# A change to a kernel

A Trainium2 kernel in raw Bass. Each change is traced through the code before it is run; then its result is given, and at the end why.

## The inputs

From the reference program:

~~~python
D_MODEL = 1024
BATCH = 1
SEQ = 256
DEPTH = 1
CHUNK = 64
Q_BLOCK = 128
SB_HEADS = 8
SB_HEAD_DIM = 64
DA_HEADS = 4
DA_HEAD_DIM = 64
SB_WIDTH = SB_HEADS * SB_HEAD_DIM
DA_WIDTH = DA_HEADS * 2 * DA_HEAD_DIM
IN_WIDTH = 3 * SB_WIDTH + 3 * DA_WIDTH
N_BRANCH = 2
ROPE_THETA = 500000.0
ROPE_DIM = DA_HEAD_DIM // 4
D_FF = ((8 * D_MODEL // 3 + 255) // 256) * 256
EPS = 1e-6
NEG_INF = -1e30
DEPTH_2 = 2
N_A = DEPTH_2 // 2
N_B = DEPTH_2 - N_A
RMS_EPS = 1e-6
FOX_HEADS = 16
FOX_HEAD_DIM = D_MODEL // FOX_HEADS
FOX_WIDTH = FOX_HEADS * FOX_HEAD_DIM
MLA_HEADS = 16
MLA_NOPE = 64
MLA_ROPE = 32
MLA_V = 64
KV_RANK = 4 * MLA_V
Q_RANK = 12 * MLA_V
ROPE_THETA_2 = 10000.0
D_FF_2 = ((8 * D_MODEL // 3 + 255) // 256) * 256
_drawn_inputs = setup_inputs
def setup_inputs(seed=0):
    out = dict(first_inputs(seed))
    for name, value in second_inputs(seed + 1).items():
        if name != "x":
            out[name + "_2"] = value
    return out
def setup_inputs(seed=0):
    import zlib
    import numpy as np
    out = dict(_drawn_inputs(seed))
    spreads = {}
    factors = {'g_q': 4.433,
     'g_k': 5.702,
     'lam_q1': 8.0,
     'lam_k2': 2.751,
     'g_sub': 4.644,
     'b_gate': 8.0,
     'g_ffn': 3.568,
     'attn_norm_2': 6.24,
     'ffn_norm_2': 3.477,
     'kv_norm_2': 8.0,
     'ckv_norm_2': 8.0,
     'cq_norm_2': 8.0,
     'final_norm_2': 2.785}
    for name, (base, spread) in spreads.items():
        noise = np.random.default_rng([zlib.crc32(name.encode()), seed]).standard_normal(out[name].shape)
        drawn = base * np.exp(spread * noise) if base else spread * noise
        out[name] = __import__('jax').numpy.asarray(drawn.astype(out[name].dtype))
    for name, factor in factors.items():
        out[name] = (out[name] * factor).astype(out[name].dtype)
    return out
~~~

## The kernel

This version passes the check below. Parts that the changes do not touch are left out, as marked.

~~~python
from contextlib import ExitStack
import numpy as np
import concourse.bass as bass
from concourse import mybir
P = 128
TOK = 256
D = 1024
NC = D // P
DFF = ((8 * D // 3 + 255) // 256) * 256
NG = DFF // 256
SLAB = 1024
SLOTS = 6
# ... lines 13 to 15 left out
HEADS = 16
# ... lines 17 to 19 left out
SB, DA, GATE, BRANCH, WOUT, FFN1 = 0, 12, 24, 40, 48, 56
# ... lines 21 to 28 left out
GAP = UV + 2
# ... lines 30 to 37 left out
V_GQ = 88
V_GK = 89
# ... lines 40 to 43 left out
V_END = V_WF + 128
C_ID = 0
C_ONES = 128
C_PAIR = 256
# ... lines 48 to 55 left out
C_COLS = 2304
C_END = 2307
# ... lines 58 to 64 left out
def trunk(nc, xT_d, slab_d, vec_d, con_d, pos_d, out_d):
    f32, f32r, i32 = mybir.dt.float32, mybir.dt.float32r, mybir.dt.int32
    ALU, ACT = mybir.AluOpType, mybir.ActivationFunctionType
    with ExitStack() as ctx:
        def sb(name, shape, dt=f32):
            return ctx.enter_context(nc.sbuf_tensor(name, shape, dt))
        def sem(name):
            return ctx.enter_context(nc.semaphore(name))
# ... lines 73 to 78 left out
        arena = sb("arena", [P, 10240])
        arena_r = sb("arena_r", [P, 8192], f32r)
        vec = sb("vec", [P, V_END])
        con = sb("con", [P, C_END])
# ... lines 83 to 86 left out
        sq = sb("sq", [P, 2 * TOK])
# ... lines 88 to 93 left out
        soft_s = sb("soft_s", [P, 2, 384])
        soft_p = sb("soft_p", [P, 2, 384])
        soft_t = sb("soft_t", [P, 2, 384])
        tmp = sb("tmp", [P, 6, TOK])
        small = sb("small", [P, 64])
        bank = [ctx.enter_context(nc.psum_tensor(f"bank{i}", [P, 512], f32)) for i in range(8)]
        def span(t, a, n):
            return t[:, a:a + n]
        def chunks(t, a, n):
            return t[:, a:a + n * TOK].rearrange("p (c t) -> p c t", t=TOK)
        sb_q, sb_k = chunks(arena, 0, 4), chunks(arena, 1024, 4)
        sb_v = span(arena, 2048, 1024).rearrange("p (t n) -> p t n", t=2)
        da_q, da_k = chunks(arena, 3072, 4), chunks(arena, 4096, 4)
        da_v = span(arena, 5120, 1024).rearrange("p (t n) -> p t n", t=2)
        gates = chunks(arena, 6144, 16)
        fox_q, fox_k = chunks(arena, 0, 8), chunks(arena, 2048, 8)
        fox_v = span(arena, 4096, 2048).rearrange("p (t n) -> p t n", t=2)
        mla_q, mla_k = chunks(arena, 0, 16), chunks(arena, 4096, 16)
        mla_v = span(arena, 8192, 2048).rearrange("p (t n) -> p t n", t=2)
        eps_v = span(arena, 8192, TOK)
        k_rope = span(arena, 3840, TOK)
        low = chunks(arena, 9216, 4)
# ... lines 116 to 119 left out
        sp_hi, sp_lo = (span(arena_r, at, 1024).rearrange("p (e n) -> p e n", e=2) for at in (4096, 5120))
        tri = span(arena_r, 6144, 2 * P)
        pick = sb("pick", [P, HEADS], f32r)
        decay = span(arena_r, 6144, 384)
        cq_hi, cq_lo = chunks(arena_r, 0, 6), chunks(arena_r, 1536, 6)
        ckv_hi, ckv_lo = chunks(arena_r, 3072, 2), chunks(arena_r, 3584, 2)
        b_hi, b_lo = chunks(arena_r, 4096, 8), chunks(arena_r, 6144, 8)
        mo_hi, mo_lo = b_hi, b_lo
        wf = span(vec, V_WF, 128).rearrange("p (k h) -> p k h", h=HEADS)
        wf_split = sb("wf_split", [P, NC, 32], f32r)
        wf_hi, wf_lo = wf_split[:, :, 0:16], wf_split[:, :, 16:32]
# ... lines 131 to 138 stand in the diff
        in_vec, in_con, in_pos, out_done = (sem(n) for n in ("in_vec", "in_con", "in_pos", "out_done"))
        loaded = [sem(f"loaded{i}") for i in range(SLOTS)]
        hi_made, lo_made, slab_done = sem("hi_made"), sem("lo_made"), sem("slab_done")
        x_ready, ahi_ready, alo_ready = sem("x_ready"), sem("ahi_ready"), sem("alo_ready")
        bhi_ready, blo_ready = sem("bhi_ready"), sem("blo_ready")
        sum_done, r_ready, col_done, col_ready = sem("sum_done"), sem("r_ready"), sem("col_done"), sem("col_ready")
        qk_taken, v_taken = sem("qk_taken"), sem("v_taken")
        z_done, z_log, z_masked, incl_done, a_exp, a_masked, sbo_done, sbo_hi, sbo_lo = (
# ... lines 147 to 154 stand in the diff
            dn_ready, do_hi, do_lo = (
                sem(n) for n in ("ds_done", "ds_taken", "ds_exp", "dp_ready", "dt_done", "dt_taken", "do_done",
                                 "do_taken", "dms_done", "dr_ready", "dn_ready", "do_hi", "do_lo"))
        mix_ready, mhi_ready, mlo_ready = sem("mix_ready"), sem("mhi_ready"), sem("mlo_ready")
        acc_done = sem("acc_done")
        low_taken, gu_taken, gu_scaled, silu_ready, up_taken, ff_made, ffhi_ready, fflo_ready = (
            sem(n) for n in ("low_taken", "gu_taken", "gu_scaled", "silu_ready", "up_taken", "ff_made", "ffhi_ready",
                             "fflo_ready"))
        wf_ready, wfhi_ready, f_done, f_abs, f_log, f_ready, c_done, pick_ready, chi_ready, decay_ready = (
            sem(n) for n in ("wf_ready", "wfhi_ready", "f_done", "f_abs", "f_log", "f_ready", "c_done", "pick_ready",
                             "chi_ready", "decay_ready"))
        s_done, s_taken, p_exp, p_ready, t_done, t_taken, o_done, o_hi, o_lo = (
            sem(n) for n in ("s_done", "s_taken", "p_exp", "p_ready", "t_done", "t_taken", "o_done", "o_hi", "o_lo"))
        epsv_ready, latms_ready, lathi_ready, latlo_ready, latsum_done, latr_ready, latcol_done, latcol_ready = (
            sem(n) for n in ("epsv_ready", "latms_ready", "lathi_ready", "latlo_ready", "latsum_done", "latr_ready", "latcol_done",
                             "latcol_ready"))
        uq_rotated, uq_nope, uk_taken, uv_taken, rope_ready, krope_ready = (
            sem(n) for n in ("uq_rotated", "uq_nope", "uk_taken", "uv_taken", "rope_ready",
                             "krope_ready"))
        uq_rope = [sem(f"uq_rope{i}") for i in range(8)]
        fin_made = sem("fin_made")
        trig_arg, trig_ready = sem("trig_arg"), sem("trig_ready")
        out_ready, fin_squared, fin_added, fin_gained = (sem(n) for n in ("out_ready", "fin_squared", "fin_added", "fin_gained"))
        sq_made, sq_added, sq_first = sem("sq_made"), sem("sq_added"), sem("sq_first")
        silu_scaled = sem("silu_scaled")
        pick_clear, f_raw, f_turned = sem("pick_clear"), sem("f_raw"), sem("f_turned")
        swap_clear, sine_signed = sem("swap_clear"), sem("sine_signed")
        tri_made, pad_clear, sp_high, sp_low = (sem(n) for n in ("tri_made", "pad_clear", "sp_high", "sp_low"))
        dve_step, act_step = sem("dve_step"), sem("act_step")
        def latent(i):
            if i < 6:
                return span(vec, V_CQ + i, 1), cq_hi[:, i, :], cq_lo[:, i, :]
            return span(vec, V_CKV + i - 6, 1), ckv_hi[:, i - 6, :], ckv_lo[:, i - 6, :]
        def lat_bank(i):
            return half((4, 0, 1, 2)[i % 4], 0)
        def gain(m, c):
            return span(vec, V_GAIN + 8 * m + c, 1)
# ... lines 192 to 205 left out
                return bank[3 if 2 * k < MLA_ROWS else 4]
            return bank[6]
        GATE_BANK = (4, 2)
        def branch(s):
# ... lines 210 to 221 stand in the diff
            return (UQ - 3 + 3 * int(step[1]) if step[1] != "0" else G0) + "RAB".index(step[0])
        UQ_STEP = {uq_slab(kind + g): kind + g for g in "0123" for kind in "RAB"}
        def uq_raw(step):
            at = uq_slab("R" + step[1]) % SLOTS
            raw = stage[:, at:at + 3, :].rearrange("p s n -> p (s n)").rearrange("p (h b c) -> p h b c", b=6, c=P)
# ... lines 227 to 237 left out
        def uq_turned(g):
            return [tmp[:, 2 * (g % 2) + i, :] for i in range(2)]
        def add_index(m):
            return 7 * m + (6 if m > 4 else 0)
        outT, gained, squared = chunks(arena, 0, 8), chunks(arena, 2048, 8), chunks(arena, 4096, 8)
# ... lines 243 to 245 left out
        def _(sp):
            for n in range(SLOTS):
                sp.dma_start(stage[:, n, :], slab_d[n]).then_inc(loaded[n], 16)
                if n == 0:
                    sp.dma_start(vec[:, :], vec_d).then_inc(in_vec, 16)
                    for i in range(4):
                        sp.dma_start(xT[:, 2 * i:2 * i + 2, :], xT_d[:, 2 * i:2 * i + 2, :]).then_inc(in_x[i], 16)
                if n == 4:
                    sp.dma_start(con[:, :], con_d).then_inc(in_con, 16)
                    sp.dma_start(pos[:, :], pos_d).then_inc(in_pos, 16)
            def load(n, at):
                m = n - SLOTS
                sp.wait_ge(lo_made, (uq_slab("B" + UQ_STEP[m][1]) if m in UQ_STEP else m) + 1)
                if n == GAP:
                    sp.dma_start(stage[:, n % SLOTS, 0:8], slab_d[at, :, 0:8]).then_inc(loaded[n % SLOTS], 16)
                else:
                    sp.dma_start(stage[:, n % SLOTS, :], slab_d[at]).then_inc(loaded[n % SLOTS], 16)
            def rotary_rows(g):
                sp.wait_ge(uq_rotated, g + 1)
                if g == 3:
                    sp.wait_ge(krope_ready, 16)
                for j in range(4):
                    for rows, t in zip((slice(64, 96), slice(96, 128)), uq_turned(g)):
                        sp.dma_start(mla_q[rows, 4 * g + j, :], t[32 * j:32 * j + 32, :]
                                     ).then_inc(uq_rope[2 * g + j // 2], 16)
            def ffn_loads(base, first=0):
                for n in range(base, base + 5):
                    load(n, n - first)
                with sp.Fori(0, NG - 1) as i:
                    for c, shift in enumerate((1, 1, -2, 0, 0, 0)):
                        n = base + 5 + c
                        sp.wait_ge(lo_made, i * SLOTS + (n + 1 - SLOTS))
                        sp.dma_start(stage[:, n % SLOTS, :],
# ... lines 279 to 298 stand in the diff
            for n in range(FOXO, FFN2):
                load(n, n)
            ffn_loads(FFN2)
            for n in range(FFN2 + 6 * NG, FFN3):
                load(n, n + (0 if n < G0 else 4 if n < UK else -3 if n < GAP else -1))
                if n - UQ in (2, 8, 11, 14):
                    rotary_rows((2, 8, 11, 14).index(n - UQ))
            ffn_loads(FFN3, 1)
            for i, (c, count) in enumerate(OUT_PARTS[:-1]):
                sp.wait_ge(out_ready, i + 1)
                sp.dma_start(out_d[:, c:c + count, :], outT[:, c:c + count, :]).then_inc(out_done, 16)
            sp.wait_ge(out_done, 16 * len(OUT_PARTS))
        @block.tensor
        def _(pe):
            def mm(out, lhsT, rhs, start):
                return nc.tensor.matmul(out, lhsT, rhs, start=start, stop=True, skip_group_check=True)
# ... lines 315 to 358 left out
            def last_rows(n, xs, hi_ready, lo_ready, head=4):
# ... lines 360 to 366 left out
                for c in range(head):
# ... lines 368 to 370 left out
                for c in range(head):
# ... lines 372 to 374 left out
                for c in range(head):
                    ended(c, mm(acc(c), w_hi[:, s1, c * P:c * P + P], x_lo, False))
                for c in range(head, NC):
# ... lines 378 to 386 left out
            def norm_cols(source, ready, count, out, done):
                pe.wait_ge(ready, count)
                for t in range(2):
                    last = mm(out[:, t:t + 1], source[0:1, t * P:(t + 1) * P], con[0:1, C_ONES:C_ONES + 1], True)
                last.then_inc(done, 1)
            def qkv_slab(J, c, n, m):
                slot = n % SLOTS
                if c < 4:
                    if J:
                        pe.wait_ge(qk_taken, 4 * J + c - 3)
# ... lines 397 to 399 left out
                    elif J != 4 or c != 1:
                        column_slab(n, slot, qk_half(J, c))
                    return
                pe.wait_ge(lo_made, n + 1)
# ... lines 404 to 410 stand in the diff
                        x = (slice(None), 4 * (c - 4) + k, slice(t * P, t * P + P))
                        last = by_tokens(w_hi[:, slot, w], w_lo[:, slot, w], half(V_BANK, t), a_hi[x], a_lo[x],
                                         c == 4 and k == 0 and t == 0)
                last.then_inc(slab_done, 1)
            def sb_scores(c):
                pe.wait_ge(qk_taken, 8)
# ... lines 417 to 438 left out
            def pair_values(v, c, out, done):
                at = [(v[:, :, (2 * c + e) * 64:(2 * c + e + 1) * 64], out[64 * e:64 * e + 64, :]) for e in range(2)]
                for e, (w, o) in enumerate(at):
                    mm(o[:, 0:TOK], w[:, 0, :], soft_t[:, e, 0:256], True)
                for e, (w, o) in enumerate(at):
                    mm(o[:, P:TOK], w[:, 1, :], soft_t[:, e, 256:384], False).then_inc(done, 1)
            def sb_values(c):
                pe.wait_ge(v_taken, 2)
                pe.wait_ge(a_masked, 2 * c + 2)
# ... lines 448 to 460 stand in the diff
                    pe.wait_ge(ds_taken, h)
                for e in range(2):
                    r = slice(64 * e, 64 * e + 64)
                    mm(bank[6 + e][:, 0:128], da_q[r, h, 0:P], da_k[r, h, 0:P], True)
# ... lines 465 to 470 left out
            def da_turn(h):
# ... lines 472 to 474 left out
                turn(soft_p[:, 0, :], bank[0]).then_inc(dt_done, 1)
# ... lines 476 to 483 left out
            def da_out_sum(h):
                pe.wait_ge(do_taken, h + 1)
                mm(half(1, 0), ones, sq[:, 0:TOK], True).then_inc(dms_done, 1)
            TILES = ((slice(0, 128), slice(0, P), slice(0, P)), (slice(128, 384), slice(P, TOK), slice(0, TOK)))
            def fox_scores(k):
                pe.wait_ge(qk_taken, 16 + 2 * (k + 1))
# ... lines 490 to 514 left out
            def turned(g):
# ... lines 516 to 518 left out
                turn(soft_p[:, g % 2, :], bank[7]).then_inc(t_done, 1)
# ... lines 520 to 621 left out
            for c in range(16):
# ... lines 623 to 625 left out
                else:
                    pe.wait_ge(qk_taken, 16)
# ... lines 628 to 631 left out
            for s in range(8):
# ... lines 633 to 636 left out
                if s == 1:
                    pe.wait_ge(ds_taken, 4)
# ... lines 639 to 784 left out
        def _(act):
            steps = [0]
            def chain(ins):
                steps[0] += 1
                ins.then_inc(act_step, 1)
                act.wait_ge(act_step, steps[0])
# ... lines 791 to 793 left out
            def next_hi(n):
                m = n + SLOTS
                if m < NSLAB:
# ... lines 797 to 804 left out
                    else:
                        cols = (slice(None), m % SLOTS, slice(0, 8 if m == GAP else SLAB))
                        hi, raw = w_hi[cols], stage[cols]
                    nc.scalar.activation(hi, raw, ACT.Copy).then_inc(hi_made, 1)
            def inverse_rms(out, sums, count):
                chain(nc.scalar.activation(out, sums, ACT.Ln, scale=1.0 / count, bias=eps[0:out.shape[0], :]))
                return nc.scalar.activation(out, out, ACT.Exp, scale=-0.5)
# ... lines 812 to 817 left out
            def square(x, index):
                if index >= 2:
                    act.wait_ge(sq_added, index - 1)
                nc.scalar.activation(sq[:, (index % 2) * TOK:(index % 2 + 1) * TOK], x, ACT.Square
                                     ).then_inc(sq_made, 1)
            def squares(m, chunks_):
                for c in chunks_:
                    if c == 0:
                        nc.scalar.activation(sumsq[:, :], xT[:, c, :], ACT.Square).then_inc(sq_first, 1)
                    else:
                        square(xT[:, c, :], add_index(m) + c - 1)
            def norm_start(m):
                for c in range(NC):
                    act.wait_ge(x_ready, 8 * (m - 1) + c + 1)
                    nc.scalar.activation(a_hi[:, c, :], xT[:, c, :], ACT.Copy, scale=gain(m, c)
                                         ).then_inc(ahi_ready, 1)
                    squares(m, (c,))
            def norm_end(m):
                act.wait_ge(sum_done, m + 1)
                inverse_rms(rB[:, :], half(7, 0), D).then_inc(r_ready, 1)
            def v_out(J, v, n):
# ... lines 839 to 841 left out
                for t in range(2):
                    last = nc.scalar.activation(v[:, t, j * TOK:(j + 1) * TOK], half(V_BANK, t), ACT.Copy,
                                                scale=r_col[:, t:t + 1])
                last.then_inc(v_taken, 1)
            def latent_split(i):
# ... lines 847 to 850 left out
                if i in (0, 6):
                    nc.scalar.activation(sumsq[:, :], raw, ACT.Square).then_inc(sq_first, 1)
                else:
                    square(raw, add_index(5) - 6 + (i - 1 if i < 6 else 5))
                nc.scalar.activation(hi, raw, ACT.Copy, scale=g).then_inc(lathi_ready, 1)
            def sb_log(c):
                for e in range(2):
                    act.wait_ge(z_done, 2 * c + e + 1)
                    t = soft_s[:, e, :]
                    chain(nc.scalar.activation(t, bank[6 + e][:, 0:384], ACT.Abs))
                    log1p_exp(t, -1.0).then_inc(z_log, 1)
            def sb_high(c):
                for e in range(2):
# ... lines 864 to 866 left out
                    nc.scalar.activation(sp_hi[:, e, 0:384], soft_p[:, e, :], ACT.Copy).then_inc(sp_high, 1)
            def sb_exp(c):
                for e in range(2):
                    act.wait_ge(incl_done, 2 * c + e + 1)
                    nc.scalar.activation(soft_t[:, e, :], bank[6 + e][:, 0:384], ACT.Exp).then_inc(a_exp, 1)
            def sb_out(c):
                act.wait_ge(sbo_done, 2 * c + 2)
                nc.scalar.activation(oa_hi[:, c, :], half(5, 0), ACT.Copy).then_inc(sbo_hi, 1)
            def da_exp(h):
                act.wait_ge(ds_taken, h + 1)
# ... lines 877 to 883 stand in the diff
                act.wait_ge(dt_done, h + 1)
                nc.scalar.activation(soft_t[:, h % 2, :], bank[0][:, 0:384], ACT.Copy).then_inc(dt_taken, 1)
            def da_squares(h):
                act.wait_ge(do_done, h + 1)
                nc.scalar.activation(o_raw[:, h % 2, :], half(5, 0), ACT.Copy)
                nc.scalar.activation(sq[:, 0:TOK], half(5, 0), ACT.Square).then_inc(do_taken, 1)
# ... lines 890 to 896 stand in the diff
                nc.scalar.activation(ob_hi[:, h, :], tmp[:, 5, :], ACT.Copy).then_inc(do_hi, 1)
            def exps(g):
                act.wait_ge(s_taken, g + 1)
                for t, cols in enumerate((slice(0, 128), slice(128, 384))):
                    i = 2 * (g % 2) + t
                    last = nc.scalar.activation(soft_p[:, g % 2, cols], soft_s[:, g % 2, cols], ACT.Exp,
                                                scale=0.125 if g < HEADS else rq_col[:, t:t + 1],
                                                bias=s_neg[:, i:i + 1], accum_out=s_sum[:, i:i + 1])
# ... lines 905 to 911 left out
            def attend(n):
                for at, steps_ in ((SB_AT, {3: sb_out, 2: sb_exp, 0: sb_log}),
                                   (DA_AT, {5: da_out, 4: da_out_norm, 3: da_squares, 2: da_turned, 0: da_exp})):
                    for lag, step in steps_.items():
                        if n - lag in at:
                            step(at[n - lag])
# ... lines 918 to 949 left out
            def silu(q, p, scaled, count):
                act.wait_ge(scaled, count)
                nc.scalar.activation(tmp[:, 2 + p, :], tmp[:, p, :], ACT.Silu).then_inc(silu_ready, 1)
            def ff_high(q, p):
                act.wait_ge(ff_made, q + 1)
                nc.scalar.activation(ff_hi[:, p, :], tmp[:, 4 + p, :], ACT.Copy).then_inc(ffhi_ready, 1)
# ... lines 956 to 958 left out
            def ffn_first(f, base):
                q = 22 * f
                for c in range(5):
                    n = base + c
                    if c == 1:
                        norm_end(2 * f + 1)
                        nc.scalar.preload_act_table_set("silu_and_others")
                        if f == 0:
                            act.wait_ge(trig_arg, 1)
                            nc.scalar.activation(q_cos[:, :], soft_s[:, 0, 0:TOK], ACT.Sin).then_inc(trig_ready, 1)
                            nc.scalar.activation(q_sin[:, :], soft_s[:, 1, 0:TOK], ACT.Sin).then_inc(trig_ready, 1)
# ... lines 970 to 1009 left out
            for c in range(NC):
                if c % 2 == 0:
                    act.wait_ge(in_x[c // 2], 16)
                nc.scalar.activation(a_hi[:, c, :], xT[:, c, :], ACT.Copy, scale=gain(0, c)).then_inc(ahi_ready, 1)
# ... lines 1014 to 1017 left out
            for n in range(DA):
                if n == 0:
                    act.wait_ge(in_con, 16)
                    norm_end(0)
# ... lines 1022 to 1043 stand in the diff
                    nc.scalar.activation(lam_exp, lam_sum, ACT.Exp).then_inc(lamx_ready, 1)
                if n - 1 in SB_AT:
                    sb_high(SB_AT[n - 1])
                if n % 6 == 5:
                    v_out(n // 6, da_v, n)
                next_hi(n)
                attend(n)
            def gates_out(c):
                act.wait_ge(g_scaled, c + 2)
                x = gates[:, c:c + 2, :]
                chain(log1p_exp(x, -1.0))
                nc.scalar.activation(x, x, ACT.Exp, scale=-1.0).then_inc(g_ready, 2)
# ... lines 1056 to 1069 stand in the diff
                attend(BRANCH + s)
                next_hi(BRANCH + s)
                j, side = branch(s)
                if side:
                    act.wait_ge(mix_ready, j + 1)
# ... lines 1075 to 1105 left out
            for i in range(9):
                n = DQ + i
                if i < 4:
                    for c in (2 * i, 2 * i + 1):
                        nc.scalar.activation(b_hi[:, c, :], xT[:, c, :], ACT.Copy, scale=gain(7, c)
# ... lines 1111 to 1161 left out
            for c in range(NC):
                act.wait_ge(x_ready, 8 * 5 + c + 1)
                nc.scalar.activation(squared[:, c, :], xT[:, c, :], ACT.Square).then_inc(fin_squared, 1)
                for i in {5: (0,), 7: (6, 7)}.get(c, ()):
                    nc.scalar.activation(gained[:, i, :], xT[:, i, :], ACT.Copy, scale=gain(6, i)).then_inc(fin_made, 1)
# ... lines 1167 to 1171 left out
        def _(dve):
            steps = [0]
            def chain(ins):
                steps[0] += 1
                ins.then_inc(dve_step, 1)
                dve.wait_ge(dve_step, steps[0])
            def times(out, a, b):
                return nc.vector.tensor_tensor(out, a, b, ALU.mult)
# ... lines 1180 to 1186 left out
            def next_lo(n):
                m = n + SLOTS - LAG
                if m < NSLAB:
# ... lines 1190 to 1193 left out
                    else:
                        cols = (slice(None), m % SLOTS, slice(0, 8 if m == GAP else SLAB))
# ... lines 1196 to 1217 left out
            def column(count, at):
                dve.wait_ge(col_done, count)
                nc.vector.tensor_copy(r_col[:, :], at).then_inc(col_ready, 1)
            def qk_out(J, c, n):
# ... lines 1222 to 1227 left out
                if c < 2 and J < 2:
                    nc.vector.scalar_tensor_tensor(q[:, chunk, :], src, 0.125, rB[:, :], ALU.mult, ALU.mult
                                                   ).then_inc(qk_taken, 1)
                else:
                    times((q, k)[of][:, chunk, :], src, rB[:, :]).then_inc(qk_taken, 1)
            def sb_softplus(c):
                for e in range(2):
                    dve.wait_ge(z_log, 2 * c + e + 1)
                    chain(nc.vector.scalar_tensor_tensor(soft_p[:, e, :], bank[6 + e][:, 0:384], 0.0,
                                                         soft_s[:, e, :], ALU.max, ALU.add))
                    own = soft_p[:, e, :].rearrange("p (b t) -> p b t", t=P)[:, 0:3:2, :]
                    below = con[:, C_TRI:C_TRI + P].unsqueeze(1).to_broadcast([P, 2, P])
                    nc.vector.scalar_tensor_tensor(own, below, 1.0, own, ALU.add, ALU.mult).then_inc(z_masked, 1)
                for e in range(2):
                    dve.wait_ge(sp_high, 2 * c + e + 1)
                    minus_hi(sp_lo[:, e, 0:384], soft_p[:, e, :], sp_hi[:, e, 0:384]).then_inc(sp_low, 1)
# ... lines 1244 to 1246 left out
            def masked_max(i, b, mask, s, cols):
                return nc.vector.tensor_tensor_reduce(
                    out=s[:, cols], in0=b[:, cols], in1=con[:, mask + cols.start:mask + cols.stop], scale=1.0,
                    scalar=-3.0e38, op0=ALU.add, op1=ALU.max, accum_out=s_max[:, i:i + 1])
            TILES = (slice(0, 128), slice(128, 384))
            def da_max(h):
                dve.wait_ge(ds_done, h + 1)
                if h:
                    dve.wait_ge(ds_exp, h)
                for e in range(2):
# ... lines 1257 to 1263 stand in the diff
                nc.vector.tensor_scalar(s_inv[:, 4:6], s_inv[:, 2:4], neg_lam, None, ALU.mult)
                for t, cols in enumerate(TILES):
                    last = nc.vector.tensor_scalar(soft_p[:, 0, cols], soft_p[:, 0, cols], s_inv[:, t:t + 1], None,
                                                   ALU.mult)
                chain(last)
                for t, cols in enumerate(TILES):
                    last = nc.vector.scalar_tensor_tensor(soft_p[:, 0, cols], soft_p[:, 1, cols],
                                                          s_inv[:, 4 + t:5 + t], soft_p[:, 0, cols], ALU.mult,
                                                          ALU.add)
                last.then_inc(dp_ready, 1)
            def da_out(h):
# ... lines 1275 to 1277 left out
                nc.vector.scalar_tensor_tensor(tmp[:, 5, :], o_raw[:, h % 2, :], g_sub, tmp[:, 4, :], ALU.mult, ALU.mult
                                               ).then_inc(dn_ready, 1)
            def da_out_low(h):
                dve.wait_ge(do_hi, h + 1)
                minus_hi(ob_lo[:, h, :], tmp[:, 5, :], ob_hi[:, h, :]).then_inc(do_lo, 1)
            def maxima(g):
# ... lines 1284 to 1287 left out
                for t, cols in enumerate(TILES):
                    last = masked_max(i + t, soft_bank(g), C_MCAUSAL, soft_s[:, g % 2, :], cols)
                chain(last)
                if g < HEADS:
                    nc.vector.tensor_scalar(s_neg[:, i:i + 2], s_max[:, i:i + 2], -0.125, None, ALU.mult
                                            ).then_inc(s_taken, 1)
                else:
                    times(s_neg[:, i:i + 2], s_max[:, i:i + 2], rq_neg).then_inc(s_taken, 1)
            def probs(g):
                i = 2 * (g % 2)
                dve.wait_ge(p_exp, g + 1)
                chain(nc.vector.reciprocal(s_inv[:, i:i + 2], s_sum[:, i:i + 2]))
                for t, cols in enumerate(TILES):
                    last = nc.vector.tensor_scalar(soft_p[:, g % 2, cols], soft_p[:, g % 2, cols],
                                                   s_inv[:, i + t:i + t + 1], None, ALU.mult)
# ... lines 1303 to 1307 left out
            def attend_first(n):
                for at, step, lag in ((SB_AT, sb_softplus, 1), (DA_AT, da_out_low, 6)):
                    if n - lag in at:
                        step(at[n - lag])
# ... lines 1312 to 1315 left out
            def attend(n):
                for at, step, lag in ((SB_AT, sb_out, 3), (DA_AT, da_out, 5), (DA_AT, da_probs, 1), (DA_AT, da_max, 0)):
# ... lines 1318 to 1350 left out
            def gate(q, p, lows):
                both_halves(tmp[:, p, :], 4 + 2 * p, p, lows + 1).then_inc(gu_taken, 1)
                dve.wait_ge(gu_taken, q + 1)
                times(tmp[:, p, :], tmp[:, p, :], rB[:, :]).then_inc(gu_scaled, 1)
            def plain_gate(n, q):
                dve.wait_ge(slab_done, n + 1)
                times(tmp[:, 0, :], half(4, 0), rB[:, :]).then_inc(gu_taken, 1)
            def silu_out(q, p):
                dve.wait_ge(silu_ready, q + 1)
                times(tmp[:, p, :], tmp[:, 2 + p, :], rB[:, :]).then_inc(silu_scaled, 1)
            def up(q, p, lows, ups):
                both_halves(tmp[:, 4 + p, :], 5 + 2 * p, 2 + p, lows + 2).then_inc(up_taken, 1)
                dve.wait_ge(up_taken, ups + 1)
                dve.wait_ge(silu_scaled, q + 1)
                times(tmp[:, 4 + p, :], tmp[:, 4 + p, :], tmp[:, p, :]).then_inc(ff_made, 1)
# ... lines 1366 to 1370 left out
            def ff_low(q, p):
                dve.wait_ge(ffhi_ready, q + 1)
                minus_hi(ff_lo[:, p, :], tmp[:, 4 + p, :], ff_hi[:, p, :]).then_inc(fflo_ready, 1)
# ... lines 1374 to 1422 left out
            for e in range(2):
                q, k = (span(vec, V_LAM + 128 * e + 64 * i, 64) for i in range(2))
                last = nc.vector.tensor_tensor_reduce(out=forget[:, 0:64] if e else tmp[:, 4, 0:64], in0=q, in1=k, scale=1.0,
                                                      scalar=0.0, op0=ALU.mult, op1=ALU.add,
                                                      accum_out=lam_sum[:, e:e + 1])
            last.then_inc(lam_ready, 1)
            nc.vector.tensor_scalar(g_sub, span(vec, V_GSUB, 1), 1.0 - LAMBDA_INIT, None, ALU.mult)
            for n in range(DA):
# ... lines 1431 to 1439 left out
            minus_hi(wf_lo, wf, wf_hi).then_inc(wf_ready, 1)
            sign, sine = small[:, 6:7], con[:, C_SIN:C_SIN + TOK]
            nc.vector.tensor_tensor_reduce(out=tmp[:, 4, 0:P], in0=con[:, C_ROT:C_ROT + P], in1=con[:, C_NEG:C_NEG + P],
                                           scale=1.0, scalar=0.0, op0=ALU.mult, op1=ALU.add, accum_out=sign
# ... lines 1444 to 1474 stand in the diff
            for c in range(16):
# ... lines 1476 to 1485 stand in the diff
                times(gates[:, c, :], half(GATE_BANK[c % 2], 0), rB[:, :]).then_inc(g_taken, 1)
                dve.wait_ge(g_taken, c + 1)
                nc.vector.tensor_scalar(gates[:, c, :], gates[:, c, :], span(vec, V_BGATE + c, 1), -87.0, ALU.add,
                                        ALU.max).then_inc(g_scaled, 1)
# ... lines 1490 to 1494 left out
            for s in range(8):
                n, (j, side) = BRANCH + s, branch(s)
# ... lines 1497 to 1500 left out
                gated = gates[:, 8 * side + 2 * j:8 * side + 2 * j + 2, :]
                dve.wait_ge(g_ready, 8 * side + 2 * j + 2)
                dve.wait_ge(slab_done, n + 1)
                times(gated, bank[branch_bank(s)][:, :].rearrange("p (c t) -> p c t", t=TOK), gated
                      ).then_inc(branch_taken, 1)
                if side:
# ... lines 1507 to 1512 left out
            ang, turns, arg, cos_arg = soft_p[:, 0, 0:TOK], soft_p[:, 1, 0:TOK], soft_s[:, 1, 0:TOK], soft_s[:, 0, 0:TOK]
            for r in (0, 64):
                last = nc.vector.tensor_copy(inv_freq[r:r + 64, :], con[64:128, C_COLS + 1:C_COLS + 2])
            chain(nc.vector.tensor_copy(arg, pos[:, :]))
            chain(nc.vector.tensor_scalar(ang, arg, inv_freq, None, ALU.mult))
            chain(nc.vector.tensor_scalar(turns, ang, 0.15915494309189535, 12582912.0, ALU.mult, ALU.add))
            chain(nc.vector.tensor_scalar(turns, turns, -12582912.0, None, ALU.add))
            for part in TWO_PI:
                chain(nc.vector.scalar_tensor_tensor(ang, turns, -part, ang, ALU.mult, ALU.add))
            chain(minus_abs(cos_arg, ang))
# ... lines 1523 to 1527 left out
            for n in range(FOX, FOXO):
# ... lines 1529 to 1535 left out
                if n == FOX + 4:
                    dve.wait_ge(f_raw, 1)
                    column(2, bank[7][:, 0:2])
                    times(tmp[0:32, 0, :], bank[7][0:32, TOK:2 * TOK], rB[0:32, :]).then_inc(f_turned, 1)
# ... lines 1540 to 1571 left out
            for i in range(9):
# ... lines 1573 to 1588 left out
                if i == 8:
# ... lines 1590 to 1593 left out
                    for r, of, at, op in ((slice(64, 96), q_cos, q_sin, ALU.add), (slice(96, 128), q_sin, q_cos, ALU.subtract)):
# ... lines 1595 to 1597 left out
                        times(k_rope[r, :], k_rope[r, :], rB[r, :]).then_inc(rope_ready, 1)
# ... lines 1599 to 1609 left out
            def uq_rope_out(g):
# ... lines 1611 to 1616 left out
                times(sin_rows, uq_bank(f"R{g}"), q_sin[:, :]).then_inc(uq_rotated, 1)
# ... lines 1618 to 1626 left out
            nc.vector.tensor_scalar(rq_col, bank[7][:, 258:260], 96.0 ** -0.5, None, ALU.mult)
            nc.vector.tensor_scalar(rq_neg, bank[7][:, 258:260], -96.0 ** -0.5, None, ALU.mult)
# ... lines 1629 to 1643 left out
            for c in range(NC):
# ... lines 1645 to 1647 left out
                if c == 5:
                    add_squares(2, sq[:, 0:TOK])
            for c in range(1, 6):
                dve.wait_ge(x_ready, 8 * 5 + c + 1)
                nc.vector.tensor_scalar(gained[:, c, :], xT[:, c, :], gain(6, c), None, ALU.mult).then_inc(fin_gained, 1)
# ... lines 1653 to 1655 left out
            for c, count in OUT_PARTS:
                times(outT[:, c:c + count, :], gained[:, c:c + count, :],
                      rB[:, :].unsqueeze(1).to_broadcast([P, count, TOK])).then_inc(out_ready, 1)
        @block.gpsimd
        def _(pool):
# ... lines 1661 to 1664 left out
            def add_squares(start, count, first):
                pool.wait_ge(sq_first, first)
                for i in range(start, start + count):
                    pool.wait_ge(sq_made, i + 1)
                    if i:
                        pool.wait_ge(sq_added, i)
                    nc.gpsimd.tensor_tensor(sumsq[:, :], sumsq[:, :], sq[:, (i % 2) * TOK:(i % 2 + 1) * TOK],
# ... lines 1672 to 1677 stand in the diff
                for e in range(2):
                    pool.wait_ge(a_exp, 2 * c + e + 1)
                    below(soft_t[:, e, :]).then_inc(a_masked, 1)
            for m in range(1, 5):
# ... lines 1682 to 1693 left out
def _constants():
    con = np.zeros((P, C_END), np.float32)
    p, f = np.arange(P)[:, None], np.arange(P)[None, :]
    con[:, C_ID:C_ID + P] = p == f
    con[:, C_ONES:C_ONES + P] = 1
    con[:, C_PAIR:C_PAIR + P] = p // 64 == f // 64
    half = ROPE_DIM // 2
    for m in range(P):
        if m % 64 < half:
            con[m + half, C_ROT + m] = -1
        elif m % 64 < ROPE_DIM:
            con[m - half, C_ROT + m] = 1
    con[:, C_TRI:C_TRI + P] = -1.0 * (p >= f)
    con[:, C_NEG:C_NEG + P] = -1
    con[:, C_TRIF:C_TRIF + P] = -8.0 * (p <= f)
    con[:, C_TRIF + P:C_TRIF + TOK] = -8
    for at, seen in ((C_MCHUNK, f // 64 <= p // 64), (C_MCAUSAL, f <= p)):
        for b in (0, 2):
            con[:, at + b * P:at + (b + 1) * P] = np.where(seen, 0, -1e30)
    inv = np.float32(500000.0) ** (-np.arange(0, ROPE_DIM, 2, dtype=np.float32) / np.float32(ROPE_DIM))
    ang = (np.arange(TOK, dtype=np.float32)[None, :] * inv[:, None]).astype(np.float32)
    con[:, C_COS:C_COS + TOK] = 1
    for m in range(P):
        if m % 64 < ROPE_DIM:
            con[m, C_COS:C_COS + TOK] = np.cos(ang[m % half])
            con[m, C_SIN:C_SIN + TOK] = np.sin(ang[m % half])
    con[:, C_COLS] = EPS
    inv = np.float32(10000.0) ** (-np.arange(0, 16, dtype=np.float32) * np.float32(2.0) / np.float32(32))
    con[64:, C_COLS + 1] = np.tile(inv, 4)
    con[64:, C_COLS + 2] = np.repeat([1, 1, -1, 1], 16)
    return con
def _slabs(a):
    def blocks(w, k, n):
        return w.reshape(k, P, n).transpose(1, 0, 2).reshape(P, k * n)
    def cols(w, n0):
        return blocks(w[:, n0:n0 + P], 8, P)
    def qkv(w, at, width, j):
        q, k, v = at + 256 * j, at + width + 256 * j, at + 2 * width + 256 * j
# ... lines 1732 to 1740 left out
    for at in (0, 1536):
# ... lines 1742 to 1796 left out
~~~

## The check

Each version is built for the chip and then run in the instruction-level simulator with its race detector on. The run must end, and the outputs must be finite and agree with the reference within bounds. A version can fail by a data race, a semaphore race, a deadlock, NaN or inf, wrong values, a read of memory that it has not written, or a refusal by the build. The simulator fills memory that was never written with NaN and refuses most reads of bytes that still belong to an earlier tile.

## Change 1, to the kernel above

~~~diff
--- before.py
+++ after.py
@@ -131,8 +131,9 @@
         ident = span(con, C_ID, P)
         ones = span(con, C_ONES, P)
         eps = span(con, C_COLS, 1)
-        lam_sum, lam_exp, neg_lam, g_sub, neg_b = (small[:, 0:2], small[:, 2:4], small[:, 4:5], small[:, 5:6],
-                                                   small[:, 48:64])
+        lam_sum, lam_exp, neg_lam, g_sub, q_scale = (small[:, 0:2], small[:, 2:4], small[:, 4:5], small[:, 5:6],
+                                                     small[:, 48:64])
+        g_swapped, eps_64 = small[:, 44:46], small[:, 46:47]
         inv_freq, rq_col, rq_neg = small[:, 7:8], small[:, 40:42], small[:, 42:44]
         s_max, s_neg, s_sum, s_inv = small[:, 8:16], small[:, 16:24], small[:, 24:32], small[:, 32:40]
         in_x = [sem(f"in_x{i}") for i in range(4)]
@@ -147,8 +148,9 @@
             sem(n) for n in ("z_done", "z_log", "z_masked", "incl_done", "a_exp", "a_masked",
                              "sbo_done", "sbo_hi", "sbo_lo"))
         g_taken, g_scaled, g_ready, branch_taken = (sem(n) for n in ("g_taken", "g_scaled", "g_ready", "branch_taken"))
-        pair_sq, pair_sum, pair_r, pair_n, pair_ready = (
-            sem(n) for n in ("pair_sq", "pair_sum", "pair_r", "pair_n", "pair_ready"))
+        pair_sq, pair_sum, k_factor, q_factor, k_normed, pair_ready, eps_made, g_clear, g_in = (
+            sem(n) for n in ("pair_sq", "pair_sum", "k_factor", "q_factor", "k_normed", "pair_ready", "eps_made",
+                             "g_clear", "g_in"))
         rot_done = [sem(f"rot_done{i}") for i in range(2)]
         lam_ready, lamx_ready, lamc_ready = sem("lam_ready"), sem("lamx_ready"), sem("lamc_ready")
         ds_done, ds_taken, ds_exp, dp_ready, dt_done, dt_taken, do_done, do_taken, dms_done, dr_ready, \
@@ -210,12 +212,13 @@
             return s % 4, s // 4
         def branch_bank(s):
             return 4 + s // 4 + 2 * (s % 2)
-        def da_pair(p):
-            return span(arena, (3072, 4096)[p % 2] + 2 * TOK * (p // 2), 2 * TOK)
-        def pair_bank(p):
-            return bank[3 if p < 2 else 0]
-        def da_swapped(p):
-            return tmp[:, 2 * (p % 2):2 * (p % 2) + 2, :]
+        def da_pair(side, j):
+            return span(arena, (3072, 4096)[side] + 2 * TOK * j, 2 * TOK)
+        PAIR_SUMS = ((1, 0), (0, 0), (1, 1), (0, 1))
+        def pair_bank(j):
+            return bank[0 if j else 3]
+        def da_swapped(side):
+            return tmp[:, 2 * side:2 * side + 2, :]
         def kv_banks(e):
             return ((0, 1), (2, 4), (0, 1), (2, 5))[e]
         def uq_slab(step):
@@ -279,20 +282,28 @@
                                      slab_d[bass.ds(i * SLOTS + (n + shift - first), 1)].rearrange("a p n -> p (a n)")
                                      ).then_inc(loaded[n % SLOTS], 16)
                 load(base + 6 * NG - 1, base + 6 * NG - 1 - first)
-            def swap_halves(p):
-                sp.wait_ge(pair_n, p + 1)
-                if p == 0:
+            def swap_halves(side, j):
+                if side:
+                    sp.wait_ge(k_normed, j + 1)
+                else:
+                    sp.wait_ge(qk_taken, 16 if j else 12)
+                if j == 0:
                     sp.wait_ge(swap_clear, 1)
-                if p >= 2:
-                    sp.wait_ge(pair_ready, p - 1)
-                x = da_pair(p).rearrange("p (c t) -> p c t", t=TOK)
+                else:
+                    sp.wait_ge(pair_ready, 2)
+                x = da_pair(side, j).rearrange("p (c t) -> p c t", t=TOK)
                 for head in (0, 64):
                     for to, at in ((head, head + 8), (head + 8, head)):
-                        sp.dma_start(da_swapped(p)[to:to + 8, :, :], x[at:at + 8, :, :]).then_inc(rot_done[p % 2], 16)
+                        sp.dma_start(da_swapped(side)[to:to + 8, :, :], x[at:at + 8, :, :]).then_inc(rot_done[side], 16)
             for n in range(SLOTS, FFN1):
                 load(n, n)
-                if n - GATE in (6, 8, 11, 12):
-                    swap_halves((6, 8, 11, 12).index(n - GATE))
+                if n == SLOTS + 2:
+                    sp.wait_ge(g_clear, 1)
+                    for head in (0, 64):
+                        for to, at in ((head, head + 8), (head + 8, head)):
+                            sp.dma_start(g_swapped[to:to + 8, :], vec_d[at:at + 8, V_GQ:V_GQ + 2]).then_inc(g_in, 16)
+                if n - GATE in (3, 6, 9, 11):
+                    swap_halves(*((0, 0), (1, 0), (0, 1), (1, 1))[(3, 6, 9, 11).index(n - GATE)])
             ffn_loads(FFN1)
             for n in range(FOX, FOXO):
                 load(n, n + {1: 1, 2: -1}.get((n - FOX) % 6, 0))
@@ -404,7 +415,7 @@
                 if J and c == 4:
                     pe.wait_ge(v_taken, J)
                 if J == 3 and c == 4:
-                    pe.wait_ge(pair_r, 2)
+                    pe.wait_ge(q_factor, 1)
                 for k in range(4):
                     w = slice(k * TOK, (k + 1) * TOK)
                     for t in range(2):
@@ -448,13 +459,20 @@
                 if c:
                     pe.wait_ge(sbo_lo, c)
                 pair_values(sb_v, c, half(5, 0), sbo_done)
-            def da_norm_sum(p):
-                pe.wait_ge(pair_sq, p + 1)
-                if p:
-                    pe.wait_ge(pair_r, p)
-                if p == 0:
+            def da_norm_sum(i):
+                side, j = PAIR_SUMS[i]
+                pe.wait_ge(pair_sq, i + 1)
+                if i == 0:
                     pe.wait_ge(v_taken, 3)
-                mm(pair_bank(p)[:, :], con[:, C_PAIR:C_PAIR + P], sq[:, :], True).then_inc(pair_sum, 1)
+                if side:
+                    mm(pair_bank(j)[:, :], con[:, C_PAIR:C_PAIR + P], sq[:, :], True).then_inc(pair_sum, 1)
+                    return
+                pe.wait_ge(k_factor, j + 1)
+                for c in range(2):
+                    for t in range(2):
+                        last = mm(pair_bank(j)[:, 4 * c + t:4 * c + t + 3:2], sq[:, c * TOK + t * P:c * TOK + t * P + P],
+                                  con[:, C_PAIR:C_PAIR + P:64], True)
+                last.then_inc(pair_sum, 1)
             def da_scores(h):
                 pe.wait_ge(pair_ready, 2 * (h // 2) + 2)
                 if h:
@@ -877,7 +895,8 @@
                 for e in range(2):
                     for t, cols in enumerate((slice(0, 128), slice(128, 384))):
                         i = 2 * e + t
-                        last = nc.scalar.activation(soft_p[:, e, cols], soft_s[:, e, cols], ACT.Exp, scale=0.125,
+                        last = nc.scalar.activation(soft_p[:, e, cols], soft_s[:, e, cols], ACT.Exp,
+                                                    scale=q_scale[:, 4 * h + i:4 * h + i + 1],
                                                     bias=s_neg[:, i:i + 1], accum_out=s_sum[:, i:i + 1])
                 last.then_inc(ds_exp, 1)
             def da_turned(h):
@@ -890,7 +909,7 @@
             def da_out_norm(h):
                 act.wait_ge(dms_done, h + 1)
                 if h == 0:
-                    act.wait_ge(pair_n, 4)
+                    act.wait_ge(k_normed, 2)
                 inverse_rms(tmp[:, 4, :], half(1, 0), P).then_inc(dr_ready, 1)
             def da_out(h):
                 act.wait_ge(dn_ready, h + 1)
@@ -1022,22 +1041,29 @@
                 if n % 6 == 5:
                     v_out(n // 6, sb_v, n)
                 next_hi(n)
-            def pair_factor(p):
-                act.wait_ge(pair_sum, p + 1)
-                if p:
-                    act.wait_ge(pair_n, p)
-                inverse_rms(tmp[:, 4:6, :].rearrange("p c t -> p (c t)"), pair_bank(p)[:, :], 64).then_inc(pair_r, 1)
-            def pair_squares(p):
-                act.wait_ge(qk_taken, 12 if p < 2 else 16)
-                nc.scalar.activation(sq[:, :], da_pair(p), ACT.Square).then_inc(pair_sq, 1)
+            def pair_squares(i):
+                side, j = PAIR_SUMS[i]
+                act.wait_ge(qk_taken, 16 if j else 12)
+                nc.scalar.activation(sq[:, :], da_pair(side, j), ACT.Square).then_inc(pair_sq, 1)
+            def keys_factor(j):
+                act.wait_ge(pair_sum, 2 * j + 1)
+                if j:
+                    act.wait_ge(k_normed, j)
+                inverse_rms(tmp[:, 4:6, :].rearrange("p c t -> p (c t)"), pair_bank(j)[:, :], 64).then_inc(k_factor, 1)
+            def queries_factor(j):
+                act.wait_ge(pair_sum, 2 * j + 2)
+                act.wait_ge(eps_made, 1)
+                out = q_scale[:, 8 * j:8 * j + 8]
+                chain(nc.scalar.activation(out, pair_bank(j)[:, 0:8], ACT.Ln, bias=eps_64))
+                nc.scalar.activation(out, out, ACT.Exp, scale=-0.5).then_inc(q_factor, 1)
             for n in range(DA, GATE):
                 if n == DA + 6:
                     pair_squares(0)
                 if n == DA + 7:
-                    pair_factor(0)
+                    keys_factor(0)
                     pair_squares(1)
                 if n == DA + 9:
-                    pair_factor(1)
+                    queries_factor(0)
                 if n == DA:
                     nc.scalar.activation(tri, con[:, C_TRI:C_TRI + 2 * P], ACT.Copy).then_inc(tri_made, 1)
                     act.wait_ge(lam_ready, 1)
@@ -1056,14 +1082,14 @@
             for c in range(16):
                 n = GATE + c
                 if c == 1:
-                    pair_factor(2)
+                    keys_factor(1)
                 if c < 2:
                     pair_squares(2 + c)
                 if c and c % 2 == 0:
                     gates_out(c - 2)
                 next_hi(n)
-                if c == 1:
-                    pair_factor(3)
+                if c == 2:
+                    queries_factor(1)
                 attend(n)
             gates_out(14)
             for s in range(8):
@@ -1257,7 +1283,9 @@
                     for t, cols in enumerate(TILES):
                         last = masked_max(2 * e + t, bank[6 + e], C_MCHUNK, soft_s[:, e, :], cols)
                 chain(last)
-                nc.vector.tensor_scalar(s_neg[:, 0:4], s_max[:, 0:4], -0.125, None, ALU.mult).then_inc(ds_taken, 1)
+                dve.wait_ge(q_factor, h // 2 + 1)
+                nc.vector.scalar_tensor_tensor(s_neg[:, 0:4], s_max[:, 0:4], -1.0, q_scale[:, 4 * h:4 * h + 4],
+                                               ALU.mult, ALU.mult).then_inc(ds_taken, 1)
             def da_probs(h):
                 dve.wait_ge(ds_exp, h + 1)
                 chain(nc.vector.reciprocal(s_inv[:, 0:4], s_sum[:, 0:4]))
@@ -1444,31 +1472,39 @@
                                            ).then_inc(sine_signed, 1)
             dve.wait_ge(sine_signed, 1)
             nc.vector.tensor_scalar(sine, sine, sign, None, ALU.mult).then_inc(sine_signed, 1)
-            def normed_pair(p):
-                x = da_pair(p)
-                dve.wait_ge(pair_r, p + 1)
-                nc.vector.scalar_tensor_tensor(x, x, span(vec, V_GQ + p % 2, 1),
-                                               tmp[:, 4:6, :].rearrange("p c t -> p (c t)"), ALU.mult, ALU.mult
-                                               ).then_inc(pair_n, 1)
-            def rotated_pair(p):
-                x, r = da_pair(p).rearrange("p (c t) -> p c t", t=TOK), da_swapped(p)
+            nc.vector.tensor_scalar(eps_64, eps, 64.0, None, ALU.mult).then_inc(eps_made, 1)
+            def normed_keys(j):
+                x = da_pair(1, j)
+                dve.wait_ge(k_factor, j + 1)
+                nc.vector.scalar_tensor_tensor(x, x, span(vec, V_GK, 1), tmp[:, 4:6, :].rearrange("p c t -> p (c t)"),
+                                               ALU.mult, ALU.mult).then_inc(k_normed, 1)
+            def rotated(side, j):
+                x, r = da_pair(side, j).rearrange("p (c t) -> p c t", t=TOK), da_swapped(side)
                 sin, cos = (con[:, at:at + TOK].unsqueeze(1).to_broadcast([P, 2, TOK]) for at in (C_SIN, C_COS))
-                dve.wait_ge(rot_done[p % 2], 64 * (p // 2 + 1))
+                dve.wait_ge(rot_done[side], 64 * (j + 1))
                 dve.wait_ge(sine_signed, 2)
-                times(r, r, sin)
-                chain(times(x, x, cos))
+                if side:
+                    times(r, r, sin)
+                    chain(times(x, x, cos))
+                else:
+                    dve.wait_ge(pair_sq, 2 * j + 2)
+                    dve.wait_ge(g_in, 64)
+                    nc.vector.scalar_tensor_tensor(r, r, g_swapped[:, 0:1], sin, ALU.mult, ALU.mult)
+                    chain(nc.vector.scalar_tensor_tensor(x, x, span(vec, V_GQ, 1), cos, ALU.mult, ALU.mult))
                 nc.vector.tensor_tensor(x, x, r, ALU.add).then_inc(pair_ready, 1)
             for n in range(DA, GATE):
                 if n == DA + 10:
-                    rotated_pair(0)
+                    rotated(0, 0)
+                if n == DA + 11:
+                    rotated(1, 0)
                 attend_first(n)
                 if n == DA:
                     dve.wait_ge(lamx_ready, 1)
                     chain(nc.vector.tensor_tensor(neg_lam, lam_exp[:, 1:2], lam_exp[:, 0:1], ALU.subtract))
                     chain(nc.vector.tensor_scalar(neg_lam, neg_lam, -LAMBDA_INIT, None, ALU.add))
                 next_lo(n)
-                if n in (DA + 8, DA + 10):
-                    normed_pair((n - DA - 8) // 2)
+                if n == DA + 8:
+                    normed_keys(0)
                 if n % 6 < 4:
                     qk_out(n // 6, n % 6, n)
                 attend(n)
@@ -1476,10 +1512,10 @@
                 n = GATE + c
                 attend_first(n)
                 next_lo(n)
-                if c in (0, 3, 6):
-                    rotated_pair(1 + c // 3)
-                if c in (1, 2):
-                    normed_pair(c + 1)
+                if c == 1:
+                    normed_keys(1)
+                if c in (3, 5):
+                    rotated(int(c == 5), 1)
                 if c == 2:
                     da_probs(0)
                 dve.wait_ge(slab_done, n + 1)
@@ -1672,6 +1708,7 @@
                                             ALU.add).then_inc(sq_added, 1)
             add_squares(0, 7, 1)
             nc.gpsimd.memset(tmp[:, 0:4, :], 0.0).then_inc(swap_clear, 1)
+            nc.gpsimd.memset(g_swapped, 0.0).then_inc(g_clear, 1)
             for part in (sp_hi, sp_lo):
                 nc.gpsimd.memset(part[:, :, 384:512].bitcast(f32), 0.0).then_inc(pad_clear, 1)
             for c in range(4):
~~~

### Trace

1. The hunks, in order.
- Names: `neg_b` becomes `q_scale` = small 48:64; new `g_swapped` 44:46 and `eps_64` 46:47.
- Semaphores: `pair_r` and `pair_n` go; `k_factor`, `q_factor`, `k_normed`, `eps_made`, `g_clear`, `g_in` come.
- Helpers are indexed (side, j); `pair_bank(j)` is bank 3 for j=0, bank 0 for j=1.
- SP: swaps after loads 27, 30, 33, 35; four small DMAs into `g_swapped` after load 8.
- PE: `wait(q_factor, 1)` before the J=3 value slabs; query sums become eight columns.
- ACT: `scale=q_scale[...]` in the exps; `keys_factor`, `queries_factor`; the last factor moves from c==1 to c==2.
- DVE: `da_max` scales by `q_scale`; `normed_keys` and `rotated` replace the old pair, at new places.
- Pool: memset of `g_swapped`.

2. Is the arithmetic right? `out[:, 4*c+t : 4*c+t+3 : 2]` names columns 4c+t and 4c+t+2, which is 4c+2e+t for e=0,1. The reader uses `4*h + i`, i=2e+t, and h=2j+c gives 8j+4c+2e+t: a match. The moving operand is con columns C_PAIR and C_PAIR+64, the indicators of rows 0-63 and 64-127. Ln(sum + 64 eps) then Exp(-0.5) gives 0.125/sqrt(mean+eps), so the old 0.125 is included. The factor is constant over one token and component, so it commutes with the rotation. The gain does not commute, and `g_swapped` carries it on the swapped rows. `s_neg = -s_max*q_scale` matches the positive scale. Values close.

3. Four matmuls with start=True write one bank. By the Trainium skill's PSUM page, a first matmul clears bits over the bank, not data, and nothing accumulates here. Columns 0:8 are all written (c=0: 0,2,1,3; c=1: 4,6,5,7) before `act` reads them.

4. `g_swapped`: pool memset, `g_clear`, SP DMAs of rows 0-15 and 64-79, 4*16=64 on `g_in`, then `dve.wait_ge(g_in, 64)`. The other rows hold the memset zero, and sin is 0 there. Pool reaches the memset after seven square additions, which need only the x loads and ACT's initial squares; SP has already issued those loads. No cycle. `eps_64` is written by DVE and guarded by `eps_made`. The printed columns of `small` (0-7, 8-39, 40-43, 44-46, 48-63) are disjoint.

5. Swaps against loads. load(27) needs lo_made 22. DVE waits in `rotated(0,0)` at n=22, having run `next_lo(21)`, which makes slab 27-LAG, a count of 28-LAG. load(30) needs 25 while DVE at n=23 has 29-LAG. The old first swap needed 25 with 28-LAG, so the new demands are looser. load(33) needs 28 with 34-LAG at c=3; load(35) needs 30 with 36-LAG at c=5. The old third swap needed 30 with 34-LAG. No deadlock.

6. Raw q is overwritten by `rotated(0,j)`. The squares are covered by `pair_sq, 2*j+2`: queries are i=1 and i=3, counts 2 and 4. The swap's read is covered by `rot_done[0]`, 64*(j+1). Reuse of tmp[0:4] for j=1 is covered by `pair_ready, 2`. The key factor in tmp 4:6 is protected by `k_normed`, and `da_out_norm(0)` waits `k_normed, 2`.

7. `sq` reuse: `pair_squares(1)` follows `pair_sum` 1, `pair_squares(2)` follows 2, and `pair_squares(3)` follows 3, all in ACT order. `da_squares(0)`, at lag 3, overwrites `sq` after `queries_factor(1)` if DA_AT's first entry is 24 or 25.

8. Bank 3: i=0 is read before `k_factor` 1, i=1 is written after it, and the J=3 value slabs wait `q_factor` 1. Closed. Bank 0: i=2 is preceded by `pair_sq` 3, after ACT waited `qk_taken` 16. i=3 waits `k_factor` 2. Its reader is `queries_factor(1)`, now at ACT c==2.

9. Who writes bank 0 next? `turn(soft_p[:, 0, :], bank[0])` in `da_turn(0)`. What orders it after ACT's Ln of `pair_bank(1)[:, 0:8]`? Before the change, DVE at c==2 ran `normed_pair(3)`, which waited `pair_r` 4 (the read of bank 0 complete), and only then `da_probs(0)`, which increments `dp_ready`. The probabilities that `da_turn(0)` turns depend on that increment, so bank 0 was protected through it.

10. Now DVE at c==2 runs no norm step. `da_probs(0)` waits `ds_exp, 1`. `da_max(0)` waits `q_factor, h // 2 + 1` = 1, not 2. The first wait for 2 is in `da_max(2)`.

11. Could `ds_exp` 1 itself come after `queries_factor(1)`? `da_probs(0)` stands before `attend(26)` on DVE and needs `da_max(0)` earlier on the same queue. `da_max` runs at lag 0 of DA_AT, so DA_AT's first position is at most 25. ACT runs `da_exp(0)` at lag 0 of the same table, in `attend(25)` or earlier. That precedes iteration c==2, where `queries_factor(1)` stands. So `ds_exp` 1, and then `dp_ready` 1, can fire before ACT reads bank 0.

12. Lines 472-474, ahead of the turn, are left out, as is PE's placement of calls. They cannot name `pair_r` or `pair_n`, which are gone, and they are unchanged, so they cannot name `q_factor`. Could another ACT semaphore serve? ACT itself waits `dt_done, 1` at lag 2, at n<=27, so only increments between `queries_factor(1)` and there qualify. `next_hi(27)` gives slab 33, which PE and DVE do not need yet. The SB steps end by n=25, since `sb_high` runs only for n-1 up to 22 and `sb_out` has lag 3. `da_exp(1)` would overwrite soft_p, which turn 0 reads. No printed increment fits.

13. Is it the same bank and quadrant? Bank 0, all 128 partitions, columns 0:8 inside the turn's columns 0:384. The PSUM page says that a PE write and a ScalarE read on one bank × quadrant need an order. ACT at c==2 first waits in `gates_out(0)` and runs `next_hi(26)`, so the Ln can be late while PE goes ahead. The turn would also overwrite the sums.

14. Weighing. Arithmetic, loads, tmp and `g_swapped` hold. The deleted `normed_pair(3)` carried the only visible order between ACT's last read of bank 0 and `da_turn(0)`, and that read moved one iteration later. A wait inside the left-out lines is the remaining way to a pass. The forecast is a data race on bank 0 between ACT's Ln in `queries_factor(1)` and PE's first turn.

Verdict before the run: it fails with a data race (chance of passing: 30 in 100).

### Result

The version failed with a data race.

~~~text
PsumBankConflict: PSUM bank conflict (core 0): PE WRITE(bank0) and the earlier Activation READ(bank0) both use PSUM bank 0, partitions 0-31, and nothing orders them: the earlier instruction is Activation instruction #124 and engine PE is only synchronized with Activation instructions through #119.
Prior Instruction I-5949 : ACT Activation wait:S[eps_made]>=1 out=[dt.float32@small_set+56:[[64, 128], [1, 8]]] in=[dt.float32@bank0_set:[[512, 128], [1, 8]], dt.float32@small_set+46:[[64, 128], [1, 1]], 1, 0] func=ActivationFunctionType.Ln  update:S[act_step]++1
Current Instruction I-1466 :  PE Matmult wait:S[dp_ready]>=1 out=[dt.float32@bank0_set:[[512, 128], [1, 128]]] in=[dt.float32@con_set:[[2307, 128], [1, 128]], dt.float32@soft_p_set:[[768, 128], [1, 128]]] start_tensor_calc=True stop_tensor_calc=True is_transpose=True tile_size=(128, 128) tile_position=(0, 0) 
~~~

## Trying a fix

Steps 9 to 11 found this: Activation #124, waiting `eps_made`, is the Ln of `queries_factor(1)`; PE's `dp_ready` matmul is `da_turn(0)`. Synchronization stops at #119, likely the last exp of `da_exp(0)`. The Ln must precede that exp, so it returns to c == 1.

~~~diff
--- before.py
+++ after.py
@@ -1089,5 +1089,5 @@
                     gates_out(c - 2)
                 next_hi(n)
-                if c == 2:
+                if c == 1:
                     queries_factor(1)
                 attend(n)
~~~

`queries_factor(1)` now precedes `attend(25)`. If the first `da_exp` runs there, `ds_exp` 1 and `dp_ready` 1 order the turn after the Ln without a new wait. The four instructions #120 to #123 fit `gates_out(0)` plus `next_hi(26)`, which supports that place. The old code waited for `pair_sum` 4 at this point too, so deadlock is unlikely. The main risk is a second race that this one hid. Chance of passing: 84 in 100.

The patched version passed the check.

The run confirms the cure: the read of bank 0 now stands before the first exps, and a chip was not used. Only the extra iteration before the read is given up. "The Ln must precede that exp" is too strong: `pe.wait_ge(q_factor, 2)` before the turn would also order the pair, though its safety from deadlock rests on PE's left-out call order. The place of `da_exp(0)` and the count for `gates_out(0)` rested on left-out lines.

## Why change 1 failed

The rule is in the Trainium skill's page "PSUM — Partial Sum Buffer": two engines that use one bank × quadrant need an order between them. Before the change, ACT read the last sums at c == 1, and `normed_pair(3)` waited for that read before `da_probs(0)` on DVE. The change both removed that wait and moved the read to c == 2, behind the increment of `ds_exp` that leads to `dp_ready`. A chip is exposed too, by a collision or by overwritten sums; that was not run.

The trace in hindsight. Steps 9 to 11 decided it, and they hold. Step 14 is too narrow where it takes `normed_pair(3)` for the only order. The patched version has no `normed_pair(3)` either and passes, so ACT's own sequence, the read before the first exps, is a second order. The old code had it too, and the move to c == 2 took it away.

Steps 9 and 12 leaned on left-out lines of `da_turn`, the PE placement and DA_AT. The message settles the point that mattered: no left-out wait orders the turn after the read. The pass of the patched version supports the closures in steps 2 to 8, in the simulator only.

The patched version leaves `da_max(0)` waiting for `q_factor` 1. The order comes from ACT's own sequence, so it rests on `queries_factor(1)` standing before the first `da_exp`.

To carry over. When a change deletes or moves a step whose wait stood before another increment on the same engine, or moves a read behind such an increment, list each PSUM bank which the wait or the place of the read protected through that increment, and check that the bank's last read still precedes its next write.
